# A change to a kernel

A Trainium2 kernel in Tile. Each change is traced through the code before it is run; then its result is given, and at the end why.

## The inputs

From the reference program:

~~~python
D_MODEL = 1024
BATCH = 1
SEQ = 2048
DEPTH = 1
GRID_W = 64
CTX_LEN = 256
N_MOD = 6
H_ATTN = 8
KV_ATTN = 2
HD_ATTN = 64
GQA_GROUP = H_ATTN // KV_ATTN
ATTN_WIDTH = H_ATTN * HD_ATTN
KV_WIDTH = KV_ATTN * HD_ATTN
ROPE_THETA = 10000.0
ROPE_PAIRS_AXIS = HD_ATTN // 4
Q_BLOCK = 128
H_GDN = 4
DK_GDN = 128
DV_GDN = 128
GDN_QK = H_GDN * DK_GDN
GDN_QKV_WIDTH = H_GDN * (2 * DK_GDN + DV_GDN)
GDN_WIDTH = H_GDN * DV_GDN
GDN_CHUNK = 64
SHORT_CONV = 3
MIX_WIDTH = ATTN_WIDTH + GDN_WIDTH
IN_SPLITS = (ATTN_WIDTH, KV_WIDTH, KV_WIDTH, GDN_QKV_WIDTH, GDN_WIDTH, H_GDN, H_GDN, H_GDN, H_GDN)
IN_WIDTH = ATTN_WIDTH + 2 * KV_WIDTH + GDN_QKV_WIDTH + GDN_WIDTH + 4 * H_GDN
D_FF = 2816
FFN_CONV = 3
EPS = 1e-6
kernel_name = "hymba_style_attn_gdn_dit_block"
_drawn_inputs = setup_inputs
def setup_inputs(seed: int = 0) -> dict:
    key = jax.random.key(seed)
    ks = jax.random.split(key, 24)
    f32 = jnp.float32
    L = DEPTH
    def normal(k, shape, scale):
        return scale * jax.random.normal(k, shape, f32)
    def gain(k, shape):
        return 1.0 + 0.05 * jax.random.normal(k, shape, f32)
    a_log = jnp.log(jax.random.uniform(ks[12], (2, L, H_GDN), f32, 1.0, 16.0))
    dt = jnp.exp(jax.random.uniform(ks[13], (2, L, H_GDN), f32, float(np.log(1e-3)), float(np.log(1e-1))))
    dt_bias = dt + jnp.log(-jnp.expm1(-dt))
    return {
        "x": normal(ks[0], (BATCH, SEQ, D_MODEL), 1.0),
        "c": normal(ks[1], (BATCH, D_MODEL), 1.0),
        "ctx": normal(ks[2], (BATCH, CTX_LEN, D_MODEL), 1.0),
        "c_ctx": normal(ks[3], (D_MODEL,), 1.0),
        "w_mod": normal(ks[4], (L, D_MODEL, N_MOD * D_MODEL), 0.5 * D_MODEL ** -0.5),
        "b_mod": normal(ks[5], (L, N_MOD * D_MODEL), 0.02),
        "norm1_g": gain(ks[6], (L, D_MODEL)),
        "w_in": normal(ks[7], (L, D_MODEL, IN_WIDTH), D_MODEL ** -0.5),
        "q_norm_g": gain(ks[8], (L, HD_ATTN)),
        "k_norm_g": gain(ks[9], (L, HD_ATTN)),
        "attn_out_g": gain(ks[10], (L, ATTN_WIDTH)),
        "conv_qkv_w": normal(ks[11], (L, SHORT_CONV, GDN_QKV_WIDTH), SHORT_CONV ** -0.5),
        "a_log_f": a_log[0],
        "a_log_b": a_log[1],
        "dt_bias_f": dt_bias[0],
        "dt_bias_b": dt_bias[1],
        "gdn_norm_g": gain(ks[14], (L, DV_GDN)),
        "w_out": normal(ks[15], (L, MIX_WIDTH, D_MODEL), MIX_WIDTH ** -0.5),
        "norm2_g": gain(ks[16], (L, D_MODEL)),
        "w_up": normal(ks[17], (L, D_MODEL, 2 * D_FF), D_MODEL ** -0.5),
        "ffn_conv_w": normal(ks[18], (L, FFN_CONV, 2 * D_FF), FFN_CONV ** -0.5),
        "ffn_conv_b": normal(ks[19], (L, 2 * D_FF), 0.02),
        "w_down": normal(ks[20], (L, D_FF, D_MODEL), D_FF ** -0.5),
        "final_norm_g": gain(ks[21], (D_MODEL,)),
    }
def setup_inputs(seed=0):
    import zlib
    import numpy as np
    out = dict(_drawn_inputs(seed))
    spreads = {}
    factors = {'ctx': 5.204,
     'norm1_g': 4.635,
     'q_norm_g': 8.0,
     'k_norm_g': 8.0,
     'attn_out_g': 25.66,
     'a_log_f': 3.335,
     'gdn_norm_g': 7.881,
     'norm2_g': 3.79,
     'ffn_conv_b': 8.0}
    for name, (base, spread) in spreads.items():
        noise = np.random.default_rng([zlib.crc32(name.encode()), seed]).standard_normal(out[name].shape)
        drawn = base * np.exp(spread * noise) if base else spread * noise
        out[name] = jnp.asarray(drawn.astype(out[name].dtype))
    for name, factor in factors.items():
        out[name] = (out[name] * factor).astype(out[name].dtype)
    return out
~~~

## The kernel

This version passes the check below. Parts that the changes do not touch are left out, as marked.

~~~python
import re
from contextlib import ExitStack, contextmanager
import numpy as np
import concourse.bass as bass
import concourse.tile as tile
from concourse import mybir
from concourse._compat import with_exitstack
F32 = mybir.dt.float32
F32R = mybir.dt.float32r
F16 = mybir.dt.float16
BF16 = mybir.dt.bfloat16
AF = mybir.ActivationFunctionType
ALU = mybir.AluOpType
AX = mybir.AxisListType.X
PSUM = bass.MemoryType.PSUM
DRAM = bass.MemoryType.DRAM
P = 128
D = 1024
KT = D // P
T = 2048
TC = 256
NCH = T // 512
NTT = T // P
NCC = TC // P
NCK = NCC + NTT
HD = 64
HA = 8
KV = 2
HG = 4
NG = 12
DFF = 2816
NJ = DFF // P
# ... lines 33 to 38 left out
RINGS = dict(s=3, o=1, g=4, p=4, hp=2, lp=2, ht=2, lt=1, q=2, h=4, fa=1, at=1, fb=2, tT=1, tk=1, st=2, t=2, fin=1)
# ... lines 40 to 43 left out
XB, LATER, KVW, DTB, PEC = 13, 3, 10.0, 5, 4.0
ADDG, LOG = (2, 3, 7), (0, 1, 2, 4)
HI, LO = 5, 17
C_C, C_CC, C_BM, C_N1, C_N2, C_FN, C_CQ, C_FC, C_FB = 0, 8, 16, 64, 72, 80, 88, 124, 256
C_END = 300
# ... lines 49 to 54 left out
def host_constants():
# ... lines 56 to 58 left out
    parts = [
# ... lines 60 to 106 left out
class Lazy:
# ... lines 108 to 113 left out
    def __getitem__(self, idx):
        idx = idx if isinstance(idx, tuple) else (idx,)
        shape, box = [], []
        for d, n in enumerate(self.shape):
            i = idx[d] if d < len(idx) else slice(None)
            a, b, _ = i.indices(n) if isinstance(i, slice) else (i, i + 1, 1)
# ... lines 120 to 129 left out
    def bitcast(self, dtype):
        return self._next(self.shape, lambda x: x.bitcast(dtype), dtype=dtype)
# ... lines 132 to 138 left out
        self.free, self.made, self.given = [0.0] * bufs, {}, {}
# ... lines 140 to 157 left out
class Plan:
# ... lines 159 to 168 left out
    def tile(self, pool, shape, dtype, tag, name, bufs):
        ring = self.rings.setdefault((id(pool), tag), Ring(bufs))
        root = Root(name, lambda: pool.tile(shape, dtype, tag=tag, name=name, bufs=bufs), ring, psum=any(pool is x for x in self.psum))
        return Lazy(root, shape, dtype)
# ... lines 173 to 256 left out
    def order(self, weights):
# ... lines 258 to 274 left out
        for o in ops:
            how, w, *ahead = weights[o.track]
            rest = level[o.idx] / top[o.track] if how == "path" else 1.0 - o.done / self.spent[o.track]
# ... lines 278 to 297 left out
        for _ in range(n):
# ... lines 299 to 353 left out
class Direct:
    def __init__(self, nc):
        self.PE, self.V, self.S, self.G, self.SY = nc.tensor, nc.vector, nc.scalar, nc.gpsimd, nc.sync
    def tile(self, pool, shape, dtype, tag, name, bufs):
        return pool.tile(shape, dtype, tag=tag, name=name, bufs=bufs)
    @contextmanager
    def group(self):
        yield
# ... lines 362 to 368 left out
):
    nc = tc.nc
    V, S, G, PE, SY = nc.vector, nc.scalar, nc.gpsimd, nc.tensor, nc.sync
    const = ctx.enter_context(tc.tile_pool(name="const", bufs=1))
    dram = ctx.enter_context(tc.tile_pool(name="dram", bufs=1, space=DRAM))
# ... lines 374 to 381 left out
    x1c = dram.tile([P, KT, T + 2], F32, name="x1c")
    h2c = dram.tile([NCH, P, KT, 512], F32, name="h2c")
    hcd = dram.tile([P, 2, KT, TC], F32, name="hcd")
    rsc = dram.tile([2, NCK, HG, 12, 3, P], BF16, name="rsc")
    cols = const.tile([P, C_END], F32, name="cols")
    SY.dma_start(out=cols, in_=cols_d)
    k32 = const.tile([P, K_TLF], F32, name="k32")
    SY.dma_start(out=k32, in_=k32_d[:, 0:K_TLF])
# ... lines 390 to 393 left out
    mod2 = const.tile([P, 32], F32, name="mod2")
    aff2 = const.tile([P, 8], F32, name="aff2")
    p12 = ExitStack()
    c1 = p12.enter_context(tc.tile_pool(name="c1", bufs=1, side="right"))
# ... lines 398 to 401 left out
    def rsqrt_pool(out, in_, n, scale, G=G):
        sh = list(out.shape)
        G.tensor_scalar(out=out, in0=in_, scalar1=scale, scalar2=EPS, op0=ALU.mult, op1=ALU.add)
        G.tensor_tensor(out=out, in0=out, in1=mhalf.broadcast_to(sh), op=ALU.pow)
    def rep_rstd(e, ps_pool, ps_tag, ps_bufs, rs_pool, rs_bufs, ps, w, tag):
        n, m = (w + P - 1) // P, min(P, w)
        rc = e.tile(rs_pool, [P, 2 * n], F32, "nrc", f"nrc_{tag}", rs_bufs)
        e.V.tensor_scalar(out=rc[:m], in0=ps[:m, :2 * n], scalar1=1.0 / D, scalar2=EPS, op0=ALU.mult, op1=ALU.add)
        e.G.tensor_tensor(out=rc[:m], in0=rc[:m], in1=mhalf[:m].broadcast_to([m, 2 * n]), op=ALU.pow)
        rs = e.tile(ps_pool, [P, 512], F32, ps_tag, f"nrs_{tag}", ps_bufs)
        dg = e.tile(rs_pool, [P, n, m], F32, "ndg", f"ndg_{tag}", rs_bufs)
        for i in range(n):
            t = min(m, w - i * P)
            e.V.tensor_scalar(out=dg[:m, i, :t], in0=ident[:m, m - t:m], scalar1=rc[:m, 2 * i:2 * i + 1], scalar2=None,
                              op0=ALU.mult)
        e.PE.matmul(out=rs[:, :w], lhsT=ones[:m, :], rhs=dg[:m].rearrange("p a b -> p (a b)")[:, :w], start=True,
                    stop=True)
        return rs[:, :w]
    def square_sum(pool, acc, x, k, tag):
        if k == 0:
            S.activation(out=acc, in_=x, func=AF.Square)
        else:
            sq = pool.tile([P, acc.shape[1]], F32, tag="nsq", name=f"nsq_{tag}_{k}", bufs=2)
            S.activation(out=sq, in_=x, func=AF.Square)
            V.tensor_tensor(out=acc, in0=acc, in1=sq, op=ALU.add)
    def norm_sums(ps_pool, ps_tag, acc, w, tag):
        ps = ps_pool.tile([P, 512], F32, tag=ps_tag, name=f"nps_{tag}")
        for i, a in enumerate(range(0, w, P)):
            b = min(a + P, w)
            a = min(a, max(b - P, 0))
            PE.matmul(out=ps[:b - a, 2 * i:2 * i + 2], lhsT=acc[:, a:b], rhs=ones[:, 0:2], start=True, stop=True)
        return ps
    def norm_stats(sq_pool, ps_pool, rs_pool, x, w, tag):
        acc = sq_pool.tile([P, w], F32, tag="nacc", name=f"nacc_{tag}")
        for k in range(KT):
            square_sum(sq_pool, acc, x[:, k, :], k, tag)
        ps = norm_sums(ps_pool, "nps", acc, w, tag)
        return rep_rstd(Direct(nc), ps_pool, "nps", 1, rs_pool, 2, ps, w, tag)
    def prods(ps, hi_l, lo_l, hi_r, lo_r, n, first=True, last=True):
# ... lines 441 to 446 left out
    def split_ring(pool, src, kt, nm, bufs=3):
        raw = pool.tile([P, 8, P], F32, tag="raw", name=f"raw_{nm}", bufs=2)
        SY.dma_start(out=raw[:, :kt], in_=src)
        ws = pool.tile([P, 2, 8, P], F32R, tag="ws", name=f"ws_{nm}", bufs=bufs)
        S.copy(out=ws[:, 0, :kt], in_=raw[:, :kt])
        G.tensor_tensor(out=ws[:, 1, :kt], in0=raw[:, :kt], in1=ws[:, 0, :kt].bitcast(F32), op=ALU.subtract)
        return ws
# ... lines 454 to 456 left out
    pst = p1.enter_context(tc.tile_pool(name="pst", bufs=2, space=PSUM, reuse_waits="tile"))
    psn = p1.enter_context(tc.tile_pool(name="psn", bufs=1, space=PSUM, reuse_waits="tile"))
    pq = ExitStack()
    xp = pq.enter_context(tc.tile_pool(name="xp", bufs=XB, side="right", reuse_waits="tile"))
    np_ = pq.enter_context(tc.tile_pool(name="np", bufs=1, side="right", reuse_waits="tile"))
    def load_w(e, src, nm_):
        ws = []
        for k in range(KT):
            if k % 2 == 0:
                raw = e.tile(xp, [P, 2, 256], F32, "x", f"raw_{nm_}{k}", XB)
# ... lines 467 to 473 left out
        ps = e.tile(ps1, [P, 512], F32, "pp", f"pq_{nm_}", 3)
# ... lines 475 to 486 left out
        e.SY.dma_start(out=t12, in_=rope_d[:, 4 * c:4 * c + 4])
        gv = rows[:, ro:ro + 64]
        e.G.tensor_tensor(out=t12[:, :, 0, :], in0=t12[:, :, 0, :],
                        in1=gv.unsqueeze(1).broadcast_to([P, 4, 64]), op=ALU.mult)
# ... lines 491 to 501 left out
        e.S.activation(out=sq, in_=pv, func=AF.Square)
        ss = e.tile(wk, [P, 4], F32, "ss", f"hss_{nm_}", 3)[:, :nh]
        e.V.tensor_reduce(out=ss, in_=sq, axis=AX, op=ALU.add)
        rsqrt_pool(ss, ss, nh, 1.0 / HD, G=e.G)
        y = e.tile(wk, [P, 4, HD], F32, "hn", f"hn_{nm_}", 2)[:, :nh, :]
        e.V.tensor_tensor(out=y, in0=pv, in1=ss.unsqueeze(2).broadcast_to([P, nh, HD]), op=ALU.mult)
# ... lines 508 to 516 left out
        e.V.tensor_tensor(out=a, in0=y, in1=t12[:, i, 0, :].unsqueeze(1).broadcast_to([P, nh, HD]), op=ALU.mult)
        e.V.tensor_tensor(out=a, in0=a, in1=b, op=ALU.add)
        return a
    def put(e, wk, a, nh, nm_, dst):
        st = e.tile(wk, [P, 4, 2, HD], F32R, "st", f"st_{nm_}", 3)[:, :nh]
        e.S.copy(out=st[:, :, 0, :], in_=a)
        e.V.tensor_tensor(out=st[:, :, 1, :], in0=a, in1=st[:, :, 0, :].bitcast(F32), op=ALU.subtract)
        def fin():
            pt = e.tile(pst, [P, 512], F32, "pt", f"pt_{nm_}", 2)
# ... lines 526 to 534 left out
    def front(plan, wk):
        V, S, G, PE, SY = plan.V, plan.S, plan.G, plan.PE, plan.SY
# ... lines 537 to 564 left out
        def stats(i, x):
            w = TC if i < 0 else 512
            ps = mk(psn, [P, 512], F32, "nps", f"nps_a{i}", 1)
            acc = mk(np_, [P, w], F32, "nacc", f"nacc_a{i}", 1)
# ... lines 569 to 589 left out
        S.activation(out=sil, in_=cols[:, 0:16].rearrange("p (b k) -> p k b", b=2), func=AF.Silu)
        mps = mk(pst, [P, 512], F32, "pt", "mps", 2)
        for nb in range(4):
# ... lines 593 to 595 left out
            for kp in range(KT // 2):
# ... lines 597 to 599 left out
                last = len(plan.ops) - 1
# ... lines 601 to 607 left out
            for j in range(4):
                cb = 4 * nb + j
                PE.transpose(out=mps[:, 2 * cb:2 * cb + 2], in_=row[:, j * P:(j + 1) * P], identity=ident[:2, :2])
        rs = stats(0, x)
        V.tensor_tensor(out=mod1, in0=mps[:, 0:32].rearrange("p (a b) -> p a b", b=2),
                        in1=cols[:, C_BM:C_BM + 16].unsqueeze(2).broadcast_to([P, 16, 2]), op=ALU.add)
        V.tensor_scalar(out=aff1, in0=mod1[:, 8:16, :], scalar1=1.0, scalar2=None, op0=ALU.add)
        V.tensor_tensor(out=aff1, in0=aff1, in1=cols[:, C_N1:C_N1 + 8].unsqueeze(2).broadcast_to([P, 8, 2]),
                        op=ALU.mult)
        plan.gate = last
        plan.track = "w"
        SY.dma_start(out=rows, in_=rows_d.partition_broadcast(P))
        wkv = []
        for k in range(KT):
            raw = mk(xp, [P, 272], F32, "x", f"raw_kv{k}", XB)
# ... lines 623 to 649 left out
        for i in range(NCH):
# ... lines 651 to 655 left out
            if i + 1 < NCH:
                x, rs = xn, stats(i + 1, xn)
# ... lines 658 to 660 left out
        rs = stats(-1, x)
# ... lines 662 to 678 left out
    with tc.tile_pool(name="wk", bufs=2, reuse_waits="tile") as wk:
        hl, ab, rows, sil, ws = front(Plan(tc, ps1, pst, psn), wk)
# ... lines 681 to 695 left out
    def decay_setup():
# ... lines 697 to 699 left out
        with tc.tile_pool(name="dp", bufs=1, side="right", reuse_waits="tile") as dp:
# ... lines 701 to 752 left out
                r = dp.tile([P, NCK, 8], F32, tag="rest", name=f"rest_{nm}")
# ... lines 754 to 763 left out
        with tc.tile_pool(name="dr", bufs=1, side="right", reuse_waits="tile") as dp:
            b16 = dp.tile([P, P], BF16, name="b16")
            V.tensor_copy(out=b16, in_=ident)
            for d in range(2):
                rt = dp.tile([n4, 12, 3, P], BF16, tag="rt", name=f"rt{d}")
                G.memset(rt, 1.0)
                for nm, sets in (("off", ((0, 0, 1.0), (1, 1, -1.0), (2, 0, 1.0))),
                                 ("loc", ((1, 1, -1.0), (2, 0, 1.0))), ("gbl", ((0, 0, 1.0),))):
                    for j in range(3):
                        pt = pst.tile([P, 1024], BF16, tag="pb", name=f"rtp{d}{nm}{j}")
# ... lines 774 to 783 left out
    rp = rpx.enter_context(tc.tile_pool(name="rp", bufs=1, reuse_waits="tile"))
    def load_g(blk):
        ws = rp.tile([P, 2, KT, P], F32R, tag="ws", name=f"ws_g{blk}", bufs=2)
        for kh in range(2):
            raw = rp.tile([P, 4, P], F32, tag="raw", name=f"raw_g{blk}_{kh}", bufs=3)
# ... lines 789 to 793 left out
    with tc.tile_pool(name="zp", bufs=2, reuse_waits="tile") as zp_:
# ... lines 795 to 811 left out
    with ExitStack() as pg:
# ... lines 813 to 815 left out
        tp = pg.enter_context(tc.tile_pool(name="tp", bufs=2, reuse_waits="tile"))
        def tokens_front(blk, y, ck0, nt, nm):
# ... lines 818 to 820 left out
            pt = pst.tile([P, 512], F32, tag="pt", name=f"pt_{nm}")
# ... lines 822 to 860 left out
        mps2 = psn.tile([P, 512], F32, tag="nps", name="mps2")
        def mod_piece(cb):
            parts = []
            for kh in range(2):
                w = rp.tile([P, 4, P], F32, tag="raw", name=f"wm2_{cb}_{kh}", bufs=3)
                SY.dma_start(out=w, in_=wm2[cb, :, 4 * kh:4 * kh + 4, :])
                G.tensor_tensor(out=w, in0=w, in1=sil[:, 4 * kh:4 * kh + 4, 0:1].broadcast_to([P, 4, P]), op=ALU.mult)
                acc = tp.tile([P, P], F32, tag="wacc", name=f"wacc_{cb}_{kh}", bufs=2)
# ... lines 869 to 871 left out
            PE.matmul(out=mps2[:, 2 * cb:2 * cb + 2], lhsT=parts[0], rhs=ones[:, 0:2], start=True, stop=True)
        def conv(blk, c, u, w):
            y = up.tile([P, 512], F32, tag="y", name=f"y{blk}_{c}", bufs=YB)[:, :w]
            for j in range(3):
                cw = cols[:, C_CQ + 3 * blk + j:C_CQ + 3 * blk + j + 1]
# ... lines 877 to 880 left out
            S.activation(out=y, in_=y, func=AF.Silu)
            return blk, y, 0 if c < 0 else NCC + 4 * c, w // P, f"{blk}_{c}"
        fronts, backs = [], []
        mods = list(range(32))
        def drain(n):
            while len(backs) > (n if blk < 8 else 0):
                backs.pop(0)()
            while len(fronts) > n:
                b = tokens_front(*fronts.pop(0))
                if b:
                    backs.append(b)
        for blk in range(NG):
# ... lines 893 to 896 left out
            for c in ([-1] if blk >= 4 else []) + list(range(NCH)):
                h_, w = ((hc[:, 0], hc[:, 1]), TC) if c < 0 else (hl[c], 512)
                ps = ps1.tile([P, 512], F32, tag="pp", name=f"pg_{blk}_{c}")
                prods(ps[:, :w], lambda k: ws[:, 0, k, :], lambda k: ws[:, 1, k, :],
                      lambda k: h_[0][:, k, :], lambda k: h_[1][:, k, :], KT)
                u = up.tile([P, 514], F32, tag="u", name=f"u_{blk}_{c}", bufs=UB)
                S.copy(out=u[:, 1:1 + w], in_=ps[:, :w])
                if c <= 0:
                    G.memset(u[:, 0:1], 0.0)
                else:
                    S.copy(out=u[:, 0:1], in_=before[:, 512:513])
                    S.copy(out=before[:, 513:514], in_=u[:, 1:2])
                    fronts.append(conv(blk, c - 1, before, 512))
                if c in (-1, NCH - 1):
                    G.memset(u[:, 1 + w:2 + w], 0.0)
                    fronts.append(conv(blk, c, u, w))
                before = u
                drain(1 if (blk, c) < (NG - 1, 2) else 0)
                if mods and not 4 <= blk < 8:
                    mod_piece(mods.pop(0))
        drain(0)
        drain(0)
        V.tensor_tensor(out=mod2, in0=mps2[:, 0:64].rearrange("p (a b) -> p a b", b=2)[:, :, 0],
                        in1=cols[:, C_BM + 16:C_BM + 48], op=ALU.add)
        V.tensor_scalar(out=aff2, in0=mod2[:, 16:24], scalar1=1.0, scalar2=None, op0=ALU.add)
        V.tensor_tensor(out=aff2, in0=aff2, in1=cols[:, C_N2:C_N2 + 8], op=ALU.mult)
    rpx.close()
    p1.close()
    pc = ExitStack()
    c2 = pc.enter_context(tc.tile_pool(name="c2", bufs=1, side="right", reuse_waits="tile"))
# ... lines 927 to 930 left out
    G.dma_start(out=kb, in_=kb_d[:, 0:B_ER])
    G.dma_start(out=er, in_=kb_d[0:12, B_ER:B_END])
    G.dma_start(out=lv16, in_=k32_d[:, K_LV:K_END])
    for h in range(HG):
        V.tensor_copy(out=i16[:, h * P:(h + 1) * P], in_=ident)
# ... lines 936 to 947 left out
    def attention(plan):
        V, S, G, PE, SY = plan.V, plan.S, plan.G, plan.PE, plan.SY
# ... lines 950 to 964 left out
        loaded.append(len(plan.ops) - 1)
        vst = plan.tile(ak, [P, NCK, KV, VW], F16, "vst", "vst", 1)
        vtop = plan.tile(ak, [P, KV], F32, "vtop", "vtop", 1)
        def values():
            raw = plan.tile(ap, [P, NCK, KV * HD], F32, "p", "vraw", RINGS["p"])
            G.dma_start(out=raw, in_=vsc.rearrange("c p x -> p c x"))
            vm = plan.tile(ak, [P, KV], F32, "vm", "vm", 1)
            for g in range(KV):
                V.tensor_reduce(out=vm[:, g:g + 1], in_=raw[:, :, g * HD:(g + 1) * HD], axis=mybir.AxisListType.XY,
                                op=ALU.max, apply_absolute_value=True)
            pt = psum("vmt", "g")
            PE.transpose(out=pt[:KV, :P], in_=vm, identity=ident)
            mt = plan.tile(ak, [KV, 1], F32, "vmt", "vm1", 1)
            V.tensor_reduce(out=mt, in_=pt[:KV, :P], axis=AX, op=ALU.max)
# ... lines 979 to 985 left out
            for g in range(KV):
                x = raw[:, :, g * HD:(g + 1) * HD]
                V.tensor_scalar(out=x, in0=x, scalar1=vi[:, g:g + 1], scalar2=None, op0=ALU.mult)
                S.copy(out=vst[:, :, g, 0:HD], in_=x)
                V.tensor_tensor(out=vst[:, :, g, HD + 1:2 * HD + 1], in0=x, in1=vst[:, :, g, 0:HD], op=ALU.subtract)
                V.tensor_copy(out=vst[:, :, g, HD:HD + 1], in_=ones[:, 0:NCK].unsqueeze(2))
        for qb in range(NTT):
            oacc = plan.tile(aq, [P, 512], F32, "oacc", f"oacc_{qb}", 2)
            for hd in range(HA):
                g = hd // (HA // KV)
                nm = f"{qb}_{hd}"
                pr = plan.tile(ap, [P, NCK, P], F32, "p", f"p_{nm}", RINGS["p"])
                mx = plan.tile(aq, [P, len(pieces)], F32, "mx", f"mx_{nm}", 4)
                for j, (a, b) in enumerate(pieces):
                    w = (b - a) * P
                    sps = psum(f"sc_{nm}_{j}", "s")
                    with plan.group():
                        for f in range(2):
                            PE.matmul(out=sps[:, :w], lhsT=qt[:, f, hd, :], rhs=kst[:, a:b, g, :],
# ... lines 1005 to 1011 left out
                if (qb, hd) == (0, 0):
                    values()
                if hd == 0 and qb + 1 < NTT:
# ... lines 1015 to 1021 left out
                for a, b in EXPS:
                    if b > HI:
                        S.copy(out=hp[:, max(a, HI):b], in_=pr[:, max(a, HI):b])
                ht = plan.tile(ap, [P, NCK, P], F16, "ht", f"ht_{nm}", RINGS["ht"])
                SY.dma_start_transpose(out=ht, in_=hp.rearrange("p c t -> p (c t)"))
                for eng, a, b in [(G, a, min(a + GLO, LO)) for a in range(0, LO, GLO)] + [(V, LO, NCK)]:
                    if a < b:
                        eng.tensor_tensor(out=lp[:, a:b], in0=pr[:, a:b], in1=hp[:, a:b], op=ALU.subtract)
                lt = plan.tile(ap, [P, NCK, P], F16, "lt", f"lt_{nm}", RINGS["lt"])
                SY.dma_start_transpose(out=lt, in_=lp.rearrange("p c t -> p (c t)"))
                hq = hd % (HA // KV)
                if hq == 0:
                    ops = psum(f"ops_{nm}", "o")
                c1 = hq * (HD + 1)
                for f, t in enumerate((ht, lt)):
                    for c0 in range(0, NCK, 6):
                        with plan.group():
                            for c in range(c0, c0 + 6):
                                PE.matmul(out=ops[:, c1:c1 + HD + 1], lhsT=t[:, c, :], rhs=vst[:, c, g, 0:HD + 1],
                                          start=f == 0 and c == 0, stop=f == 1 and c == NCK - 1)
                                if f == 0:
                                    PE.matmul(out=ops[:, c1:c1 + HD], lhsT=t[:, c, :],
                                              rhs=vst[:, c, g, HD + 1:2 * HD + 1], start=False, stop=False)
                if hq == HA // KV - 1:
# ... lines 1046 to 1048 left out
                    V.scalar_tensor_tensor(out=oacc[:, (hd - (HA // KV) + 1) * HD:(hd + 1) * HD].rearrange("p (h x) -> p h x", h=(HA // KV)),
# ... lines 1050 to 1065 left out
    def delta(plan, d):
        V, S, G, PE, SY = plan.V, plan.S, plan.G, plan.PE, plan.SY
        s0 = None
        ys = [None]
        for l in range(1, 7):
            y = plan.tile(gh, [P, 512], F16, f"y{d}{l}", f"y{d}{l}", 1)
            V.tensor_copy(out=y, in_=i16)
            ys.append(y)
# ... lines 1074 to 1076 left out
        for step in range(NCK):
            ck = chunk_of(d, step)
            nm = f"{d}_{step}"
            lat = ck >= NCC
            last = step == NCK - 1
# ... lines 1082 to 1093 left out
            def bank(n_):
                return plan.tile(psa, [P, 512], F32, "g", f"{n_}_{nm}", RINGS["g"])
            def f32t(n_):
                ring, bufs = FT[n_]
                return plan.tile(gf, [P, 512], F32, f"{ring}{d}", f"{n_}_{nm}", bufs)
            def f16t(n_):
                return plan.tile(gh, [P, 512], F16, f"h{d}", f"{n_}_{nm}", RINGS["h"])
# ... lines 1101 to 1127 left out
            S.copy(out=lh, in_=db)
# ... lines 1129 to 1134 left out
            G.tensor_tensor(out=ll, in0=db, in1=lh, op=ALU.subtract)
            pt = bank("pt0")
            with plan.group():
                for h in range(HG):
                    PE.matmul(out=pt[:, hs[h]], lhsT=tt[:, hs[h]], rhs=i1, start=True, stop=True)
            S.copy(out=t, in_=pt)
            for l in range(1, 7):
# ... lines 1142 to 1165 left out
                S.copy(out=half(t, b, 1 - d), in_=cols_of(pa[:, 0:256], b))
                S.copy(out=half(tt, b, d), in_=cols_of(pa[:, 256:512], b))
            it = f16t("it")
            V.tensor_tensor(out=it, in0=i16, in1=t, op=ALU.subtract)
# ... lines 1170 to 1200 left out
            if s0 is not None:
# ... lines 1202 to 1215 left out
            S.copy(out=vn, in_=pv)
            if not last:
# ... lines 1218 to 1222 left out
                if s0 is None:
# ... lines 1224 to 1227 left out
            if lat:
# ... lines 1229 to 1234 left out
                if first:
                    ot = f32t("o")
                    S.copy(out=ot, in_=po)
                    SY.dma_start(out=o_l[lt], in_=ot)
                else:
                    ot = plan.tile(gf, [P, 512], F32, f"fin{d}", f"fin_{nm}", RINGS["fin"])
# ... lines 1241 to 1243 left out
            if not last:
                s0 = s1
            yield
# ... lines 1247 to 1249 left out
    for step in range(NCK):
        for d in range(2):
            plan.track = f"d{d}"
            next(both[d])
    plan.issue(dict(a=("work", 1.0), d0=("path", DW), d1=("path", DW, STAG)))
    p2.close()
    pc.close()
    p12.close()
    p3 = ExitStack()
    w3 = p3.enter_context(tc.tile_pool(name="w3", bufs=1, reuse_waits="tile"))
    psn = p3.enter_context(tc.tile_pool(name="psn3", bufs=1, space=PSUM, reuse_waits="tile"))
    pt3 = p3.enter_context(tc.tile_pool(name="pt3", bufs=2, space=PSUM, reuse_waits="tile"))
    ps3 = p3.enter_context(tc.tile_pool(name="ps3", bufs=5, space=PSUM, reuse_waits="tile"))
    hp3 = p3.enter_context(tc.tile_pool(name="hp3", bufs=1, side="right", reuse_waits="tile"))
    def load_h2(pool, tag, bufs, tb):
        h2 = hp3.tile([P, 2, KT, 512], F32R, tag="h2", name=f"h2_{tb}")
        for k in range(KT):
            raw = pool.tile([P, 512], F32, tag=tag, name=f"h2raw_{tb}_{k}", bufs=bufs)
            SY.dma_start(out=raw, in_=h2c[tb, :, k, :])
            S.copy(out=h2[:, 0, k, :], in_=raw)
            V.tensor_tensor(out=h2[:, 1, k, :], in0=raw, in1=h2[:, 0, k, :].bitcast(F32), op=ALU.subtract)
        return h2
    def output(plan, x3, s3, ol3):
        V, S, G, PE, SY = plan.V, plan.S, plan.G, plan.PE, plan.SY
# ... lines 1274 to 1277 left out
        def mixed(tb, i, ol):
            lt = 4 * tb + i
            raw = mk(s3, [P, 3, 512], F32, "oraw", f"oraw_{lt}", 4)
            for j, src in enumerate((oat, osm, zsc)):
                SY.dma_start(out=raw[:, j, :], in_=src[lt])
            oa, og, oz = raw[:, 0, :], raw[:, 1, :], raw[:, 2, :]
# ... lines 1284 to 1297 left out
            def turn():
                for j, src in enumerate((oa, og)):
                    pt = mk(pt3, [P, 512], F32, "pt", f"pto_{lt}_{j}", 2)
                    with plan.group():
                        for k in range(4):
                            PE.transpose(out=pt[:, k * P:(k + 1) * P], in_=src[:, k * P:(k + 1) * P], identity=ident)
                    hi, lo = (ol[:, f, 4 * j:4 * j + 4, i * P:(i + 1) * P] for f in range(2))
                    pv = pt.rearrange("p (k t) -> p k t", k=4)
                    S.copy(out=hi, in_=pv)
                    V.tensor_tensor(out=lo, in0=pv, in1=hi.bitcast(F32), op=ALU.subtract)
            return turn
        def weights(tb, cb):
            raw = mk(w3, [P, 8, P], F32, "raw", f"raw_o{tb}_{cb}", 2)
            SY.dma_start(out=raw, in_=wo[cb])
            ws = mk(w3, [P, 2, 8, P], F32R, "ws", f"ws_o{tb}_{cb}", 3)
            S.copy(out=ws[:, 0], in_=raw)
            G.tensor_tensor(out=ws[:, 1], in0=raw, in1=ws[:, 0].bitcast(F32), op=ALU.subtract)
            return ws
        def normed(xv, tb):
            acc = mk(s3, [P, 512], F32, "nacc", f"nacc_b{tb}", 2)
            S.activation(out=acc, in_=xv[:, 0, :], func=AF.Square)
            for k in range(1, KT):
                sq = mk(s3, [P, 512], F32, "nsq", f"nsq_b{tb}_{k}", 2)
                S.activation(out=sq, in_=xv[:, k, :], func=AF.Square)
                V.tensor_tensor(out=acc, in0=acc, in1=sq, op=ALU.add)
            yield
            ps = mk(psn, [P, 512], F32, "nps", f"nps_b{tb}", 1)
            for j in range(4):
                PE.matmul(out=ps[:, 2 * j:2 * j + 2], lhsT=acc[:, j * P:(j + 1) * P], rhs=ones[:, 0:2], start=True,
                          stop=True)
            rs = rep_rstd(plan, psn, "nps", 1, s3, 2, ps, 512, f"b{tb}")
            for k in range(KT):
                V.scalar_tensor_tensor(out=xv[:, k, :], in0=xv[:, k, :], scalar=aff2[:, k:k + 1], in1=rs,
                                       op0=ALU.mult, op1=ALU.mult)
                S.activation(out=xv[:, k, :], in_=xv[:, k, :], func=AF.Identity, bias=mod2[:, 8 + k:9 + k])
# ... lines 1333 to 1335 left out
        h2_l = [plan.wrap(h2c[i], [P, KT, 512], F32) for i in range(NCH)]
        h2 = None
        nxt = new_ol(order[0])
        wts = [(tb, cb) for tb in order for cb in range(KT)]
        ready = []
        for i in range(4):
            turn = mixed(order[0], i, nxt)
            if i == 1:
                ready.append(weights(*wts.pop(0)))
            turn()
        pend = None
        for n, tb in enumerate(order):
# ... lines 1348 to 1351 left out
            for cb in range(KT):
                SY.dma_start(out=xv[:, cb, :], in_=xt[tb][:, cb, :])
                if wts:
                    ready.append(weights(*wts.pop(0)))
                ws = ready.pop(0)
                ps = mk(ps3, [P, 512], F32, "pp", f"po_{tb}_{cb}", 5)
                for k in range(KT):
                    with plan.group():
                        PE.matmul(out=ps, lhsT=ws[:, 0, k, :], rhs=ol[:, 0, k, :], start=k == 0, stop=False)
                        PE.matmul(out=ps, lhsT=ws[:, 0, k, :], rhs=ol[:, 1, k, :], start=False, stop=False)
                        PE.matmul(out=ps, lhsT=ws[:, 1, k, :], rhs=ol[:, 0, k, :], start=False, stop=k == KT - 1)
                    if k == KT // 2:
                        plan.gate = len(plan.ops) - 1
                V.scalar_tensor_tensor(out=xv[:, cb, :], in0=ps, scalar=mod2[:, cb:cb + 1], in1=xv[:, cb, :],
                                       op0=ALU.mult, op1=ALU.add)
                if cb % 2:
                    SY.dma_start(out=x1c[:, cb - 1:cb + 1, 1 + tb * 512:1 + (tb + 1) * 512], in_=xv[:, cb - 1:cb + 1, :])
                if n + 1 < len(order):
                    if cb % 2:
                        turn()
                    else:
                        turn = mixed(order[n + 1], cb // 2, nxt)
                if cb == 1 and pend:
                    next(pend)
                if cb == 3 and pend:
                    next(pend, None)
                if cb == 4 and n + 1 == len(order):
                    h2 = mk(hp3, [P, 2, KT, 512], F32R, "h2", "h2_0", 1)
                    for k in range(KT):
                        raw = mk(s3, [P, 512], F32, "osq", f"h2raw_0_{k}", 2)
                        SY.dma_start(out=raw, in_=h2_l[0][:, k, :])
                        S.copy(out=h2[:, 0, k, :], in_=raw)
                        V.tensor_tensor(out=h2[:, 1, k, :], in0=raw, in1=h2[:, 0, k, :].bitcast(F32), op=ALU.subtract)
            pend = normed(xv, tb)
        next(pend)
        next(pend, None)
        plan.keep([h2])
        plan.issue(dict(o=("work", 1.0)))
        return h2.get()
    with ExitStack() as p3a:
        x3 = p3a.enter_context(tc.tile_pool(name="x3", bufs=2, reuse_waits="tile"))
        s3 = p3a.enter_context(tc.tile_pool(name="s3", bufs=2, reuse_waits="tile"))
        ol3 = p3a.enter_context(tc.tile_pool(name="ol3", bufs=2, reuse_waits="tile"))
        h2 = output(Plan(tc, psn, pt3, ps3), x3, s3, ol3)
        zc = s3.tile([P, KT], F32, name="zc", bufs=1)
        G.memset(zc, 0.0)
        SY.dma_start(out=x1c[:, :, 0], in_=zc)
        SY.dma_start(out=x1c[:, :, T + 1], in_=zc)
    h4p = p3.enter_context(tc.tile_pool(name="h4p", bufs=1, reuse_waits="tile"))
    hd4 = p3.enter_context(tc.tile_pool(name="hd4", bufs=1, reuse_waits="tile"))
    s4 = p3.enter_context(tc.tile_pool(name="s4", bufs=2, reuse_waits="tile"))
    def finish(x2, tb, cut, rs, ks=range(KT)):
        c0, c1 = cut
        for k in ks:
            V.scalar_tensor_tensor(out=x2[:, k, c0:c1], in0=x2[:, k, c0:c1], scalar=cols[:, C_FN + k:C_FN + k + 1], in1=rs,
                                   op0=ALU.mult, op1=ALU.mult)
            if k % 4 == 3:
# ... lines 1409 to 1509 stand in the diff
def weight_blocks(w, n):
    k, m = w.shape
    return np.ascontiguousarray(w.reshape(k // P, P, m // n, n).transpose(2, 1, 0, 3))
def lay_out(x, c, ctx, c_ctx, w_mod, b_mod, norm1_g, w_in, q_norm_g, k_norm_g, attn_out_g, conv_qkv_w,
            a_log_f, a_log_b, dt_bias_f, dt_bias_b, gdn_norm_g, w_out, norm2_g, w_up, ffn_conv_w,
            ffn_conv_b, w_down, final_norm_g):
    k32, kb, rope = host_constants()
    w_in = w_in[0]
    wkv = np.concatenate([w_in[:, 512:768], w_in[:, 2816:2832]], axis=1)
    conv = conv_qkv_w[0].reshape(3, NG, P).transpose(2, 1, 0).reshape(P, NG * 3)
    perm = np.arange(2 * NJ).reshape(2, NJ).T.reshape(-1)
    fconv = ffn_conv_w[0].reshape(3, 2 * NJ, P)[:, perm].transpose(2, 1, 0).reshape(P, 2 * NJ * 3)
    cols = np.concatenate(
        [col_tiles(c[0]), col_tiles(c_ctx), col_tiles(b_mod[0]), col_tiles(norm1_g[0]), col_tiles(norm2_g[0]),
         col_tiles(final_norm_g), conv, fconv, ffn_conv_b[0].reshape(2 * NJ, P)[perm].T], axis=1)
    rows = np.concatenate([q_norm_g[0], k_norm_g[0], attn_out_g[0], gdn_norm_g[0], a_log_f[0], a_log_b[0],
                           dt_bias_f[0], dt_bias_b[0]])
    wmb = weight_blocks(w_mod[0], P)
    return dict(
        xt=np.ascontiguousarray(x[0].reshape(NCH, 512, KT, P).transpose(0, 3, 2, 1)),
        ct=np.ascontiguousarray(ctx[0].reshape(TC, KT, P).transpose(2, 1, 0)),
        cols=np.ascontiguousarray(cols), rows=rows, k32=k32, kb=kb, rope=rope,
        wm1=weight_blocks(w_mod[0][:, :2 * D], 512), wm2=np.ascontiguousarray(wmb[16:]),
        wig=weight_blocks(w_in[:, 768:2304], P), wiq=weight_blocks(w_in[:, 0:512], 256),
        wiz=weight_blocks(w_in[:, 2304:2816], 256), wikv=weight_blocks(wkv, 272)[0],
        wo=weight_blocks(w_out[0], P), wu=np.ascontiguousarray(weight_blocks(w_up[0], P)[perm]),
        wd=weight_blocks(w_down[0], P),
    )
_ORDER = ["xt", "ct", "cols", "rows", "k32", "kb", "rope", "wm1", "wm2", "wig", "wiq", "wiz", "wikv", "wo", "wu", "wd"]
def kernel(**inputs):
    import concourse.bacc as bacc
    from concourse.bass_utils import run_bass_kernel_spmd
    nc = bacc.Bacc("TRN2", target_bir_lowering=False, num_devices=1)
    laid = lay_out(**{k: np.asarray(v) for k, v in inputs.items()})
    arrays, args = {}, []
    for name in _ORDER:
        a = np.ascontiguousarray(laid[name])
        arrays[f"in_{name}"] = a
        args.append(nc.dram_tensor(f"in_{name}", a.shape, mybir.dt.from_np(a.dtype), kind="ExternalInput").ap())
    out = nc.dram_tensor("out_0", (NCH, P, KT, 514), F32, kind="ExternalOutput").ap()
    with tile.TileContext(nc, schedule_with_timeline_sim=True) as tc:
        kernel_body(tc, *args, out)
    r = run_bass_kernel_spmd(nc, [arrays], core_ids=[0])
    o = r.results[0]["out_0"]
    parts = [o[i][:, :, (1 if i == 0 else 0):(513 if i == NCH - 1 else 512)] for i in range(NCH)]
    full = np.concatenate(parts, axis=2)
    return np.ascontiguousarray(full.transpose(2, 1, 0)).reshape(1, T, D)
~~~

## The check

Each version is built for the chip and then run in the instruction-level simulator with its race detector on. The run must end, and the outputs must be finite and agree with the reference within bounds. A version can fail by a data race, a semaphore race, a deadlock, NaN or inf, wrong values, a read of memory that it has not written, or a refusal by the build. The simulator fills memory that was never written with NaN and refuses most reads of bytes that still belong to an earlier tile. Tile gives a tile its slot at its first write; tiles of one tag take their slots in the order in which the code first writes them, while other ready work may be reordered; a deadlock over slots is found when the kernel is built.

## Change 1, to the kernel above

~~~diff
--- before.py
+++ after.py
@@ -1409,101 +1409,160 @@
                 SY.dma_start(out=out[tb, :, k - 3:k + 1, c0:c1], in_=x2[:, k - 3:k + 1, c0:c1])
     carry = s4.tile([P, 2 * NJ, 2], F32, name="carry", bufs=1)
     G.memset(carry, 0.0)
-    pend = None
+    parts = [(a, min(8, NJ - a)) for a in range(0, NJ, 8)]
+    units = []
     for tb in range(NCH):
+        units += [("u", tb, b, 0, KT) for b in range(2 * NJ)]
+        units += [("d", tb, cb, a, n) for cb in range(KT) for a, n in parts]
+    raws, made = {}, {}
+    def fetch(u):
+        if u < len(units):
+            how, tb, b, a, n = units[u]
+            raws[u] = w3.tile([P, 8, P], F32, tag="raw", name=f"raw_{how}{tb}_{b}_{a}", bufs=2)
+            SY.dma_start(out=raws[u][:, :n], in_=wu[b] if how == "u" else wd[b, :, a:a + n, :])
+    def leading(u):
+        if u < len(units):
+            how, tb, b, a, n = units[u]
+            made[u] = w3.tile([P, 2, 8, P], F32R, tag="ws", name=f"ws_{how}{tb}_{b}_{a}", bufs=3)
+            S.copy(out=made[u][:, 0, :n], in_=raws[u][:, :n])
+    def rest(u):
+        if u < len(units):
+            n = units[u][4]
+            V.tensor_tensor(out=made[u][:, 1, :n], in0=raws[u][:, :n], in1=made[u][:, 0, :n].bitcast(F32),
+                            op=ALU.subtract)
+            del raws[u]
+            fetch(u + 2)
+    def last_norm(x2, tb):
+        acc = s4.tile([P, 512], F32, tag="nacc", name=f"nacc_f{tb}")
+        for k in range(KT):
+            square_sum(s4, acc, x2[:, k, 0:512], k, f"f{tb}")
+            yield
+        ps = norm_sums(psn, "nps", acc, 512, f"f{tb}")
+        yield
+        rs = rep_rstd(Direct(nc), psn, "nps", 1, s4, 2, ps, 512, f"f{tb}")
+        yield
+        for k in range(0, KT, 2):
+            finish(x2, tb, (0, 512), rs, range(k, k + 2))
+            yield
+    halves = {}
+    def after_up(tb, b, ps):
         W = 514 if tb == NCH - 1 else 512
-        cuts = [(0, 258), (258, 514)] if W > 512 else [(0, 512)]
-        if h2 is None:
-            h2 = load_h2(s4, "pc", 3, tb)
-        hid = []
-        for j in range(NJ):
-            halves = []
-            for f in range(2):
-                b = 2 * j + f
-                ws = split_ring(w3, wu[b], KT, f"u{tb}_{b}")
+        ue = s4.tile([P, 516], F32, tag="ue", name=f"ue_{tb}_{b}", bufs=3)
+        G.tensor_copy(out=ue[:, 0:2], in_=carry[:, b, :])
+        S.copy(out=ue[:, 2:514], in_=ps)
+        if tb < NCH - 1:
+            G.tensor_copy(out=carry[:, b, :], in_=ue[:, 512:514])
+        else:
+            G.memset(ue[:, 514:516], 0.0)
+        yield
+        cv = s4.tile([P, 514], F32, tag="cv", name=f"cv_{tb}_{b}", bufs=3)
+        fw = [cols[:, C_FC + 3 * b + i:C_FC + 3 * b + i + 1] for i in range(3)]
+        V.tensor_scalar(out=cv[:, :W], in0=ue[:, 0:W], scalar1=fw[0], scalar2=cols[:, C_FB + b:C_FB + b + 1],
+                        op0=ALU.mult, op1=ALU.add)
+        for i in (1, 2):
+            V.scalar_tensor_tensor(out=cv[:, :W], in0=ue[:, i:i + W], scalar=fw[i], in1=cv[:, :W],
+                                   op0=ALU.mult, op1=ALU.add)
+        halves[b % 2] = cv
+        yield
+        if b % 2:
+            gt, vl = halves[0], halves[1]
+            S.activation(out=gt[:, :W], in_=gt[:, :W], func=AF.Silu)
+            V.tensor_tensor(out=vl[:, :W], in0=gt[:, :W], in1=vl[:, :W], op=ALU.mult)
+            hd = hd4.tile([P, 2, 514], F32R, tag="hid", name=f"hid_{tb}_{b // 2}", bufs=NJ)
+            S.copy(out=hd[:, 0, :W], in_=vl[:, :W])
+            V.tensor_tensor(out=hd[:, 1, :W], in0=vl[:, :W], in1=hd[:, 0, :W].bitcast(F32), op=ALU.subtract)
+            hids.append(hd)
+    with tc.manual_schedule():
+        for u in range(2):
+            fetch(u)
+        for u in range(2):
+            leading(u)
+            rest(u)
+        post, pend = iter(()), None
+        for u, (how, tb, b, a, n) in enumerate(units):
+            W = 514 if tb == NCH - 1 else 512
+            cuts = [(0, 258), (258, 514)] if W > 512 else [(0, 512)]
+            last = (tb, b) == (NCH - 1, KT - 1) and how == "d"
+            next(post, None)
+            leading(u + 2)
+            next(post, None)
+            rest(u + 2)
+            next(post, None)
+            if how == "u":
+                if b == 0:
+                    hids = []
+                ws = made.pop(u)
                 ps = ps3.tile([P, 512], F32, tag="pp", name=f"pu_{tb}_{b}")
                 prods(ps, lambda k: ws[:, 0, k, :], lambda k: ws[:, 1, k, :],
                       lambda k: h2[:, 0, k, :], lambda k: h2[:, 1, k, :], KT)
-                ue = s4.tile([P, 516], F32, tag="ue", name=f"ue_{tb}_{b}", bufs=3)
-                G.tensor_copy(out=ue[:, 0:2], in_=carry[:, b, :])
-                S.copy(out=ue[:, 2:514], in_=ps)
-                if tb < NCH - 1:
-                    G.tensor_copy(out=carry[:, b, :], in_=ue[:, 512:514])
-                else:
-                    G.memset(ue[:, 514:516], 0.0)
-                cv = s4.tile([P, 514], F32, tag="cv", name=f"cv_{tb}_{b}", bufs=3)
-                fw = [cols[:, C_FC + 3 * b + i:C_FC + 3 * b + i + 1] for i in range(3)]
-                V.tensor_scalar(out=cv[:, :W], in0=ue[:, 0:W], scalar1=fw[0], scalar2=cols[:, C_FB + b:C_FB + b + 1],
-                                op0=ALU.mult, op1=ALU.add)
-                for i in (1, 2):
-                    V.scalar_tensor_tensor(out=cv[:, :W], in0=ue[:, i:i + W], scalar=fw[i], in1=cv[:, :W],
-                                           op0=ALU.mult, op1=ALU.add)
-                halves.append(cv)
-            gt, vl = halves
-            S.activation(out=gt[:, :W], in_=gt[:, :W], func=AF.Silu)
-            V.tensor_tensor(out=vl[:, :W], in0=gt[:, :W], in1=vl[:, :W], op=ALU.mult)
-            hd = hd4.tile([P, 2, 514], F32R, tag="hid", name=f"hid_{tb}_{j}", bufs=NJ)
-            S.copy(out=hd[:, 0, :W], in_=vl[:, :W])
-            G.tensor_tensor(out=hd[:, 1, :W], in0=vl[:, :W], in1=hd[:, 0, :W].bitcast(F32), op=ALU.subtract)
-            hid.append(hd)
-            if j == 1 and pend:
-                pend()
-        h2 = None
-        x2 = h4p.tile([P, KT, 514], F32, tag="x2", name=f"x2_{tb}")
-        for cb in range(KT):
-            pss_ = [ps3.tile([P, 512], F32, tag="pp", name=f"pdn_{tb}_{cb}_{i}") for i in range(len(cuts))]
-            parts = [(a, min(8, NJ - a)) for a in range(0, NJ, 8)]
+                post = after_up(tb, b, ps)
+                if pend and b >= 4:
+                    next(pend, None)
+                continue
             def down(i, a, n, ws):
                 c0, c1 = cuts[i]
                 prods(pss_[i][:, :c1 - c0], lambda k: ws[:, 0, k, :], lambda k: ws[:, 1, k, :],
-                      lambda k: hid[a + k][:, 0, c0:c1], lambda k: hid[a + k][:, 1, c0:c1], n,
+                      lambda k: hids[a + k][:, 0, c0:c1], lambda k: hids[a + k][:, 1, c0:c1], n,
                       first=a == 0, last=a + n == NJ)
-            def split_down(a, n):
-                return split_ring(w3, wd[cb, :, a:a + n, :], n, f"d{tb}_{cb}_{a}")
-            xp_ = s4.tile([P, 514], F32, tag="pc", name=f"x1p_{tb}_{cb}", bufs=3)
-            SY.dma_start(out=xp_[:, :W], in_=x1c[:, cb, tb * 512:tb * 512 + W])
-            def gated(i):
+            def gated(i, b=b, cuts=cuts):
                 c0, c1 = cuts[i]
-                V.scalar_tensor_tensor(out=x2[:, cb, c0:c1], in0=pss_[i][:, :c1 - c0],
-                                       scalar=mod2[:, 24 + cb:25 + cb], in1=xp_[:, c0:c1], op0=ALU.mult, op1=ALU.add)
-            def squares(i):
+                V.scalar_tensor_tensor(out=x2[:, b, c0:c1], in0=pss_[i][:, :c1 - c0],
+                                       scalar=mod2[:, 24 + b:25 + b], in1=xp_[:, c0:c1], op0=ALU.mult, op1=ALU.add)
+            def squares(i, b=b, cuts=cuts):
                 c0, c1 = cuts[i]
-                square_sum(s4, accs[i], x2[:, cb, c0:c1], cb, f"fin{i}")
+                square_sum(s4, accs[i], x2[:, b, c0:c1], b, f"fin{i}")
             def reps(i, ps):
                 return rep_rstd(Direct(nc), *((pt3, "pt", 2) if i else (psn, "nps", 1)), s4, 2, ps, cuts[i][1] - cuts[i][0], f"fin{i}")
-            if tb == NCH - 1 and cb == 0:
-                accs = [s4.tile([P, c1 - c0], F32, tag="nacc", name=f"nacc_fin{c0}") for c0, c1 in cuts]
-            if (tb, cb) == (NCH - 1, KT - 1):
-                ws = [split_down(a, n) for a, n in parts]
-                w = [c1 - c0 for c0, c1 in cuts]
-                with tc.manual_schedule():
-                    for p, w_ in zip(parts, ws):
-                        down(0, *p, w_)
-                    gated(0)
-                    squares(0)
-                    down(1, *parts[0], ws[0])
-                    ps = norm_sums(psn, "nps", accs[0], w[0], "fin0")
-                    down(1, *parts[1], ws[1])
-                    rs = reps(0, ps)
-                    finish(x2, tb, cuts[0], rs, range(0, 4))
-                    down(1, *parts[2], ws[2])
-                    gated(1)
-                    squares(1)
-                    ps = norm_sums(pt3, "pt", accs[1], w[1], "fin1")
-                    finish(x2, tb, cuts[0], rs, range(4, KT))
-                    rs = reps(1, ps)
-                    finish(x2, tb, cuts[1], rs)
-            else:
-                for a, n in parts:
-                    ws = split_down(a, n)
-                    for i in range(len(cuts)):
-                        down(i, a, n, ws)
-                for i in range(len(cuts)):
-                    gated(i)
+            if a == 0:
+                if b == 0:
+                    x2 = h4p.tile([P, KT, 514], F32, tag="x2", name=f"x2_{tb}")
                     if tb == NCH - 1:
-                        squares(i)
-        def pend(x2=x2, tb=tb):
-            finish(x2, tb, (0, 512), norm_stats(s4, psn, s4, x2[:, :, 0:512], 512, f"f{tb}"))
+                        accs = [s4.tile([P, c1 - c0], F32, tag="nacc", name=f"nacc_fin{c0}") for c0, c1 in cuts]
+                    else:
+                        h2 = hp3.tile([P, 2, KT, 512], F32R, tag="h2", name=f"h2_{tb + 1}")
+                pss_ = [ps3.tile([P, 512], F32, tag="pp", name=f"pdn_{tb}_{b}_{i}") for i in range(len(cuts))]
+                xp_ = s4.tile([P, 514], F32, tag="pc", name=f"x1p_{tb}_{b}", bufs=3)
+                SY.dma_start(out=xp_[:, :W], in_=x1c[:, b, tb * 512:tb * 512 + W])
+                tails = []
+            if last:
+                tails.append((a, n, made.pop(u)))
+                if a + n < NJ:
+                    continue
+                for p in tails:
+                    down(0, *p)
+                gated(0)
+                squares(0)
+                down(1, *tails[0])
+                ps = norm_sums(psn, "nps", accs[0], cuts[0][1] - cuts[0][0], "fin0")
+                down(1, *tails[1])
+                rs = reps(0, ps)
+                finish(x2, tb, cuts[0], rs, range(0, 4))
+                down(1, *tails[2])
+                gated(1)
+                squares(1)
+                ps = norm_sums(pt3, "pt", accs[1], cuts[1][1] - cuts[1][0], "fin1")
+                finish(x2, tb, cuts[0], rs, range(4, KT))
+                rs = reps(1, ps)
+                finish(x2, tb, cuts[1], rs)
+                continue
+            ws = made.pop(u)
+            for i in range(len(cuts)):
+                down(i, a, n, ws)
+            if a == parts[1][0] and tb < NCH - 1:
+                raw = s4.tile([P, 512], F32, tag="pc", name=f"h2raw_{tb + 1}_{b}", bufs=3)
+                SY.dma_start(out=raw, in_=h2c[tb + 1, :, b, :])
+                S.copy(out=h2[:, 0, b, :], in_=raw)
+                V.tensor_tensor(out=h2[:, 1, b, :], in0=raw, in1=h2[:, 0, b, :].bitcast(F32), op=ALU.subtract)
+            if a + n == NJ:
+                def post_down(b=b, gated=gated, squares=squares, tb=tb, n=len(cuts)):
+                    for i in range(n):
+                        gated(i)
+                        if tb == NCH - 1:
+                            squares(i)
+                    yield
+                post = post_down()
+                if b == KT - 1:
+                    pend = last_norm(x2, tb)
     p3.close()
 def col_tiles(v):
     return np.ascontiguousarray(v.reshape(-1, P).T)
~~~

### Trace

1. The diff, hunk by hunk.
 - `parts`, `units`: a flat list, per `tb` 44 up units, then 8×3 down units with a = 0, 8, 16 and n = 8, 8, 6.
 - `fetch`, `leading`, `rest`: replace `split_ring`; tags "raw" (bufs 2) and "ws" (bufs 3) of `w3`; the subtract moves from G to V.
 - `last_norm`: a generator replacing `norm_stats` plus `finish`; "nacc", "nsq", "nrc", "ndg" of `s4`, "nps" of `psn`.
 - `after_up`: a generator for "ue", "cv", `carry`, "hid"; the low part of `hd` moves from G to V.
 - The main loop sits wholly in `tc.manual_schedule()`; posts run one unit late.
 - Down units: "x2", `accs`, `pss_`, "pc", the next `h2` loaded piecewise, and the last block through `tails`.

2. Weight ring "raw". The prologue fetches raw0 and raw1. `leading(0)` and `rest(0)` read raw0, then `fetch(2)` takes its slot: both readers precede it in program order. `rest(1)` fetches raw3 likewise. At u = 0, `leading(2)`, `rest(2)` and `fetch(4)` follow; in general raw u+4 follows both readers of raw u+2. At the end `u < len(units)` guards all three functions, with 272 units in all: 4×(44+24). Shapes: `raws[u][:, :n]` is [128, n, 128], against `wu[b]` (8 k-tiles) or `wd[b, :, a:a + n, :]`. No slot waits on a later instruction.

3. Ring "ws". ws0 and ws1 come from the prologue, ws2 at u = 0, then the matmuls of unit 0. At u = 1, ws3 needs ws0's slot, whose matmuls are already issued. In the last block, units 269, 270 and 271 must all be held in `tails`. `leading(271)` runs at u = 269 and takes the slot of ws268, whose matmuls were issued at u = 268. `leading(272)` and later do nothing. Three live tiles in three slots: it fits exactly.

4. Does `post` run to its end? `after_up` has two yields, hence three segments, and each unit makes three `next(post, None)` calls before using anything new. For b = 0: segment 1 writes ue from PSUM, segment 2 writes cv, segment 3 skips. For b = 1, segment 3 uses `halves[0]` and `halves[1]`, then appends `hd`. For b = 43, all segments run at the head of the first down unit, so `hids` has 22 entries before `down` reads `hids[0]`. `hids = []` at b = 0 of the next `tb` comes after every down of the old one has been traced.

5. Late binding. `gated` takes `b` and `cuts` by default argument, but `pss_`, `xp_` and `x2` from the enclosing scope. It runs in the first `next(post, None)` of the following unit. `pss_` and `xp_` are rebound only under `if a == 0`, later in that same unit; `x2` is rebound only at b = 0 of a down. After cb = 7 the next unit is an up unit, which rebinds none of them. `post_down` binds `tb` and `len(cuts)`. At the last unit group, cb = 6's gate and squares run at the head of unit 269, before its new `pss_`. Each name still refers to the right tile.

6. "pc", three slots: xp_0, h2raw_0, xp_1, then h2raw_1 in a freed slot. `gated` of cb 0 runs at the head of cb 1's first unit, before h2raw_1, so its read is already issued. The readers of h2raw_0, the S copy and the V subtract, precede xp_2 as well. In the last `tb` only xp tiles appear.

7. The next `h2`. The tile of tag "h2" (one slot) is made at down b = 0; its first write is at a = 8 of cb 0. The old `h2` is read only by up units of this `tb`, all traced by then, so S waits on earlier PE work only. `a == parts[1][0]` holds once per cb for cb 0..7, so all eight k slices of both halves are written before up b = 0 of tb+1. h2_0 comes from `output`. At tb = 3 none is requested, and no up unit follows. Every byte read has a writer.

8. `last_norm`. It needs 8 + 1 + 1 + 4 = 14 yields, with calls at b = 4..43, 40 of them. It therefore ends near b = 18. Cb 7's gate ran at the head of b = 0, so x2 is complete when the squares start. The next x2's first write is in the following down phase, after the `finish` DMAs. `range(k, k + 2)` still reaches k = 3 and 7, so `k % 4 == 3` stores both halves. With `pend` tested only in up units, the last `tb` uses the tails path alone.

9. PSUM. "nps" has one slot: `ps` is read by V into rc before `rs` is first written by PE, and nothing else takes "nps" between the yields. At the end fin0's ps and rs use psn, fin1's the two "pt" slots; fin0's rs is last read by `finish(..., range(4, KT))` before `reps(1, ps)`. "pp" with five slots: at most two live `pss_` plus the next two. Banks: 1 + 2 + 5 = 8. Two accumulation groups never share a bank, so one group's start, which by the Trainium skill's PSUM page clears bits over a whole bank, cannot reach the other's.

10. "nacc", default two slots: f0, f1, f2, then `accs`' two. The accs' first writes are at squares of cb 0 and tb 3, after `last_norm` of tb 2. "cv" with three: cv3 takes cv0's slot, whose last reader was the segment 3 of b = 1. "hid" with 22: the first rewrite in tb+1 follows all downs.

11. Engines. The V subtracts read two SBUF tensors starting at partition 0 and write F32R, the form `load_h2` uses. The Vector page's hang needs inputs in different quadrants, absent here. G touches ue, `carry` and the pow only, all SBUF. PSUM is read by S and V.

12. Does one long manual block order things badly? Every dependency found points backward in program order, on each queue, SY's included: its fetch waits on V and S work traced earlier, its output DMA on `finish` traced earlier. No cycle forms. The waits themselves come from Tile's tracking, as in the old manual block, which already reused "nps" inside. Space: tags, shapes and bufs are unchanged.

13. Values: conv taps, carry and cuts are as before; x1c and h2c are read over the same ranges after `output`. Left-out `prods` is called with the same argument forms.

14. Weighing: no fault found. The riskiest new access is the deferred `gated` through the shared names `pss_` and `xp_`, closed by `next(post, None)` standing before the `if a == 0` rebinding. The forecast is that it passes.

Verdict before the run: it passes the check (chance of passing: 85 in 100).

### Result

The version passed the check. It also gave the right result on a Trainium2 chip.

## Why change 1 passed

A near version read memory that it had not written, or went out of bounds:

~~~text
RuntimeError: Attempt to read data for sbuf tensor x2_2_36491 (id: 3628) accessed memory that's potentially conflicting with
  - x2_1_33947 (line 1518, id: 3354)
~~~

From that version to this one:

~~~diff
--- before.py
+++ after.py
@@ -1505,9 +1505,9 @@
                       lambda k: hids[a + k][:, 0, c0:c1], lambda k: hids[a + k][:, 1, c0:c1], n,
                       first=a == 0, last=a + n == NJ)
-            def gated(i):
+            def gated(i, b=b, cuts=cuts):
                 c0, c1 = cuts[i]
                 V.scalar_tensor_tensor(out=x2[:, b, c0:c1], in0=pss_[i][:, :c1 - c0],
                                        scalar=mod2[:, 24 + b:25 + b], in1=xp_[:, c0:c1], op0=ALU.mult, op1=ALU.add)
-            def squares(i):
+            def squares(i, b=b, cuts=cuts):
                 c0, c1 = cuts[i]
                 square_sum(s4, accs[i], x2[:, b, c0:c1], b, f"fin{i}")
~~~

The easiest place to break was the delay of `gated` by one unit. `post_down` runs at the first `next(post, None)` of the next unit, after the `for` header has rebound `b` and the loop body has rebound `cuts`. `def gated(i, b=b, cuts=cuts)` freezes both; `x2`, `pss_` and `xp_` are rebound only after that call.

The near version lacked the defaults, so `gated` read the later values (Python's closure rule, seen in the code). Column block 7's gate then ran at the head of the next up unit with `b` 0, and each block's result landed one slice on. For `tb` 0 and 1 every slice was still written, with the wrong block's data: finite, and no read to refuse.

For `tb` 2 the next unit belongs to `tb` 3, whose `cuts` is `[(0, 258), (258, 514)]`, while `n=len(cuts)` had been frozen at 1. Only columns 0:258 of slice 0 of x2_2 were written; 258:512 still held x2_1. That matches the message, which names x2_2 against x2_1. The reader is likely the `square_sum` over `x2[:, k, 0:512]` at `k` 0 in `last_norm`; the message does not name it.

The trace in hindsight. The forecast was right. Step 5 decided it: it found `b` and `cuts` frozen by default argument and the three shared names rebound only later. It did not note that the later `cuts` differs only when `tb` 3 follows, the fact behind the near version's message.

Step 9 is false in "Two accumulation groups never share a bank": `norm_sums` puts four start/stop matmuls for width 512 into one "nps" bank (three for 258). They are safe because each is complete in one matmul, so cleared bits spoil no sum. Step 7 is too narrow in saying that the old `h2` is read only by up units: the V subtract that makes its low half reads `h2[:, 0]` too, but it was traced before those units, so the order holds.

The recounts hold: 272 units, 14 yields against 40 calls, three live "ws" tiles. Step 13 rests on the left-out `prods`. The run settles the single manual block and the space.

To carry over. When work is deferred into a later loop trip through a closure or generator, list each loop-level name it reads and check that it is bound at definition or not rebound before the deferred call; include the trip where a size such as `cuts` changes.
